# A change to a kernel

A Trainium2 kernel in raw Bass. Each change is traced through the code before it is run; then its result is given, and at the end why.

## The inputs

From the reference program:

~~~python
D_MODEL = 1024
BATCH = 1
SEQ = 512
DEPTH = 1
HEAD_DIM = 64
MOBA_HEADS = 8
MOBA_WIDTH = MOBA_HEADS * HEAD_DIM
MOBA_BLOCK = 256
MOBA_TOPK = 3
MOBA_Q_BLOCK = 64
ALIBI_MAX = 8.0
GLA_HEADS = 4
GLA_DK = 64
GLA_DV = 128
GLA_KEY_WIDTH = GLA_HEADS * GLA_DK
GLA_VAL_WIDTH = GLA_HEADS * GLA_DV
GLA_GATE_RANK = 16
GLA_GATE_TAU = 16.0
GLA_CHUNK = 64
MIX_WIDTH = MOBA_WIDTH + GLA_VAL_WIDTH
PROJ_WIDTH = 3 * MOBA_WIDTH + 2 * GLA_KEY_WIDTH + 2 * GLA_VAL_WIDTH + GLA_GATE_RANK
N_EXPERTS = 32
TOP_K = 4
D_EXPERT = D_MODEL
SWIGLU_ALPHA = 1.702
SWIGLU_LIMIT = 7.0
MOE_ROW_BLOCK = 128
PLE_DIM = 256
EPS = 1e-6
kernel_name = 'hybrid_moba_gla_moe_ple'
_drawn_inputs = setup_inputs
def setup_inputs(seed: int = 0) -> dict:
    key = jax.random.key(seed)
    ks = jax.random.split(key, 19)
    L = DEPTH
    def nrm(k, shape, scale):
        return jax.random.normal(k, shape, jnp.float32) * scale
    return {
        'x': nrm(ks[0], (BATCH, SEQ, D_MODEL), 1.0),
        'p': nrm(ks[1], (DEPTH, BATCH, SEQ, PLE_DIM), 1.0),
        'g_mix': 1.0 + nrm(ks[2], (L, D_MODEL), 0.01),
        'w_in': nrm(ks[3], (L, D_MODEL, PROJ_WIDTH), D_MODEL ** -0.5),
        'w_gla_gate': nrm(ks[4], (L, GLA_GATE_RANK, GLA_KEY_WIDTH), GLA_GATE_RANK ** -0.5),
        'b_gla_gate': nrm(ks[5], (L, GLA_KEY_WIDTH), 0.1),
        'g_gla_norm': 1.0 + nrm(ks[6], (L, GLA_DV), 0.01),
        'w_out': nrm(ks[7], (L, MIX_WIDTH, D_MODEL), MIX_WIDTH ** -0.5),
        'g_ffn': 1.0 + nrm(ks[8], (L, D_MODEL), 0.01),
        'w_router': nrm(ks[9], (L, D_MODEL, N_EXPERTS), D_MODEL ** -0.5),
        'b_router': nrm(ks[10], (L, N_EXPERTS), 0.01),
        'w1': nrm(ks[11], (L, N_EXPERTS, D_MODEL, 2 * D_EXPERT), D_MODEL ** -0.5),
        'b1': nrm(ks[12], (L, N_EXPERTS, 2 * D_EXPERT), 0.01),
        'w2': nrm(ks[13], (L, N_EXPERTS, D_EXPERT, D_MODEL), D_EXPERT ** -0.5),
        'b2': nrm(ks[14], (L, N_EXPERTS, D_MODEL), 0.01),
        'w_ple_gate': nrm(ks[15], (L, D_MODEL, D_MODEL), D_MODEL ** -0.5),
        'w_ple_proj': nrm(ks[16], (L, PLE_DIM, D_MODEL), PLE_DIM ** -0.5),
        'g_ple': 1.0 + nrm(ks[17], (L, D_MODEL), 0.01),
        'g_final': 1.0 + nrm(ks[18], (D_MODEL,), 0.01),
    }
def setup_inputs(seed=0):
    import zlib
    import numpy as np
    out = dict(_drawn_inputs(seed))
    spreads = {}
    factors = {'g_gla_norm': 12.562,
     'b1': 25.215,
     'b2': 96.544,
     'g_ple': 200.0,
     'g_final': 199.029,
     'g_mix': 2.981,
     'g_ffn': 11.529,
     'b_router': 13.264}
    for name, (base, spread) in spreads.items():
        noise = np.random.default_rng([zlib.crc32(name.encode()), seed]).standard_normal(out[name].shape)
        drawn = base * np.exp(spread * noise) if base else spread * noise
        out[name] = __import__('jax').numpy.asarray(drawn.astype(out[name].dtype))
    for name, factor in factors.items():
        out[name] = (out[name] * factor).astype(out[name].dtype)
    return out
~~~

## The kernel

This version passes the check below. Parts that the changes do not touch are left out, as marked.

~~~python
from contextlib import ExitStack
import concourse.bass as bass
from concourse import mybir
F32 = mybir.dt.float32
I32 = mybir.dt.int32
U32 = mybir.dt.uint32
U8 = mybir.dt.uint8
F32R = mybir.dt.float32r
ALU = mybir.AluOpType
ACT = mybir.ActivationFunctionType
AX = mybir.AxisListType
P = 128
SEQ = 512
D = 1024
NT = SEQ // P
NC = D // P
# ... lines 17 to 20 left out
RANK = 16
TAU = 16.0
NE = 32
# ... lines 24 to 30 stand in the diff
MAXFULL = (SEQ - 1) // CAP
LIMIT = 7.0
# ... lines 33 to 35 left out
NK = 12
STRIP = 32
# ... lines 38 to 47 stand in the diff
    with ctx:
        def sb(name, shape, dt=F32):
# ... lines 50 to 52 left out
        f_rows = nc.dram_tensor("f_rows", (SEQ, D), F32, kind="Internal").ap()
        def scope(*shapes):
            with ExitStack() as held_here:
                return [held_here.enter_context(nc.sbuf_tensor(name, shape, dt)) for name, shape, dt in shapes]
# ... lines 57 to 63 stand in the diff
            for s in shape:
                n *= s
            v = W[:, at:at + n]
# ... lines 67 to 69 left out
        xs = in_w(4096, NT, D)
# ... lines 71 to 82 left out
        gffn = W[:, 22528:23552]
        H = sb("H", [P, NT, D])
# ... lines 85 to 91 left out
        before = sb("before", [P, P])
# ... lines 93 to 130 left out
        slot_gate = sb("slot_gate", [P, 2 * NBLK])
# ... lines 132 to 144 left out
        _, wagh, wagl, _, PWl = scope(("skip1", [P, 3712], F32), ("wagh", [P, NC, RANK], F32R), ("wagl", [P, NC, RANK], F32R),
# ... lines 146 to 163 left out
        key, rnk, pos, off = (M[:, a:a + NE] for a in (3584, 3616, 3648, 3680))
        cmp3 = M[:, 2560:2560 + NE * NE].rearrange("p (b e) -> p b e", b=NE)
        oh_tok = M[:, 4640:5152].rearrange("p (a e) -> p a e", e=NE)
        BB, HID, selS, OH, _, BBS, HIDT, tok_rows, _, T1, T2, XG, XT, SIG, _, sel = scope(
# ... lines 168 to 171 left out
            ("XG", [CAP, D], F32), ("XT", [P, NC, CAP], F32), ("SIG", [P, NQ, 256], F32),
            ("skip6", [P, 8192], F32), ("sel", [P, P], F32R))
        def w_slot(k):
            return W[:, k * 2048:(k + 1) * 2048]
        TL, = scope(("TL", [P, 9728], F32))
# ... lines 177 to 183 stand in the diff
        slot_tok, GT = gst[0:CAP, :], gst[CAP:P, :]
        ps = ctx.enter_context(nc.psum_tensor("ps", [P, 8, 512], F32))
# ... lines 186 to 195 left out
        w_in_s = [sem(f"w_slot_in{k}") for k in range(NK)]
# ... lines 197 to 268 left out
        pp_out = sem("pp_out")
        ple_scaled = sem("ple_scaled")
# ... lines 271 to 278 left out
        w1_used = sem("w1_used")
        w2_used = sem("w2_used")
# ... lines 281 to 291 left out
        comb_added = sem("comb_added")
        count_ready = sem("count_ready")
        gate_hi_out = sem("gate_hi_out")
# ... lines 295 to 298 left out
        slot_gates_out = sem("slot_gates_out")
# ... lines 300 to 306 left out
        y_tile_out = sem("y_tile_out")
        gple_in = sem("gple_in")
        gfin_in = sem("gfin_in")
        gate_split = sem("gate_split")
# ... lines 311 to 324 left out
        GRP_GATE = 9
        GRP = {"qk_g": 11, "v_g": 15, "q": 19, "k": 23, "ktok": 27, "r": 29, "v": 33}
# ... lines 327 to 333 stand in the diff
        dbase = [0, 128, 384, 768]
# ... lines 335 to 351 stand in the diff
                sp.wait_ge(w1_used, (b - 1) * NC + (k + 1))
                load_chunk(sp, k, e)
        def load_w2(sp, b, e):
            for j in range(4):
                sp.wait_ge(w2_used, (b - 1) * 4 + (j + 1))
                load_chunk(sp, NC + j, e)
        def load_gate(sp, g):
            sp.dma_start(w_slot(g).rearrange("p (c n) -> p c n", c=2),
                         w_ple_gate[0, 256 * g:256 * (g + 1), :].rearrange("(c p) n -> p c n", p=P)).then_inc(w_in_s[g], 16)
        def tail_parts(t):
            return [(0, D)] if t < NT - 1 else [(0, 512), (512, D)]
        def extra_count(eng):
            return eng.value_load(tab[0:1, NBLK:NBLK + 1], min_val=0, max_val=NEXTRA)
        block = ctx.enter_context(nc.Block())
        @block.sync
        def _(sp):
# ... lines 368 to 412 left out
            load_chunk(sp, 11, 0)
# ... lines 414 to 418 left out
            with sp.Fori(0, n + (NE - 2)) as i:
                b = i + 2
                before_e = sp.value_load(tab[0:1, bass.ds(b - 1, 1)], min_val=0, max_val=NE - 1)
                e = sp.value_load(tab[0:1, bass.ds(b, 1)], min_val=0, max_val=NE - 1)
# ... lines 423 to 432 stand in the diff
                sp.wait_ge(o_ready, t + 1)
                sp.dma_start(out[0, t * P:(t + 1) * P, :], OUTB[:, t % 2]).then_inc(o_stored[t % 2], 16)
# ... lines 435 to 437 left out
        def _(pool):
            made = [0]
            def link(ins):
                made[0] += 1
                ins.then_inc(pool_step, 1)
                pool.wait_ge(pool_step, made[0])
# ... lines 444 to 497 left out
            def gather(b):
# ... lines 499 to 501 left out
                pool.indirect_dma_start(XG[0:rows], None, f_rows,
                                        bass.IndirectOffsetOnAxis(ap=row_of[0:rows, b:b + 1].bitcast(U32), axis=0),
# ... lines 504 to 508 left out
            def ple_rstd(t):
                pool.wait_ge(pp_ss, t + 1)
                link(pool.tensor_scalar(ss[:, 5:6], ss[:, 7:8], 1.0 / D, EPS, ALU.mult, ALU.add))
                pool.tensor_tensor(rstd[:, 5:6], ss[:, 5:6], mhalf[:, 0:1], ALU.pow).then_inc(pp_rs, 1)
                pool.wait_ge(pp_rs, t + 1)
            pool.memset(selS[:].bitcast(F32), 0.0).then_inc(pair_ready, 1)
            gather(1)
            ple_rstd(0)
            pool.wait_ge(slot_gates, 1)
            pool.iota(tok_rows[:], [[1, SEQ]], base=-SEQ, channel_multiplier=0, allow_small_or_imprecise_dtypes=True).then_inc(tok_row_ready, 1)
            def scale_ple(i):
                t, w = i // GPARTS, D // GPARTS
# ... lines 521 to 527 stand in the diff
                    pool.wait_ge(tab_ready, 1)
# ... lines 529 to 540 stand in the diff
        @block.scalar
        def _(act):
# ... lines 543 to 550 left out
            act.activation(wagh[:], wag[:], ACT.Copy).then_inc(wag_hi, 1)
            act.wait_ge(turned_out, 1)
            for g in range(NC):
                act.wait_ge(proj, g + 1)
                act.activation(aTh[:, g], ps[:, g], ACT.Copy, scale=vc[:, g:g + 1]).then_inc(proj_out, 1)
            def upper(i):
                act.wait_ge(wst_in[0], 16 * (i + 1))
                for k in range(4):
                    if i == 0:
                        act.wait_ge(xs_ready, NT)
                    elif k < 3:
# ... lines 562 to 564 left out
                    act.activation(PWh[:, 2 * k:2 * k + 2], wst[:, 0, 2 * k:2 * k + 2], ACT.Copy).then_inc(p_hi, 1)
                    if i == 0 and k == 2:
                        evac(GRP_AG, agT)
            def evac(g, dst, scale=1.0):
                act.wait_ge(proj, g + 1)
                act.activation(dst, ps[0:dst.shape[0], g % 4], ACT.Copy, scale=scale).then_inc(proj_out, 1)
# ... lines 571 to 602 left out
            for hp in range(2):
                act.wait_ge(proj, GRP["ktok"] + hp + 1)
                act.activation(ktok[:, :, hp * P:(hp + 1) * P], ps[:, (GRP["ktok"] + hp) % 4].rearrange("p (t f) -> p t f", t=NT),
                               ACT.Copy).then_inc(proj_out, 1)
            for t in range(NT):
# ... lines 608 to 615 left out
                act.activation(rg[:, t], ps[:, g % 4], ACT.Copy).then_inc(sig_r, 1)
# ... lines 617 to 621 left out
            def late_values(t):
                act.wait_ge(proj, GRP["v"] + t + 1)
                act.activation(v_[:, t], ps[:, LATE_BANK[t]], ACT.Copy).then_inc(proj_out, 1)
# ... lines 625 to 629 left out
            def pt_copy(u):
# ... lines 631 to 634 left out
                act.activation(PTs[:, u % 2, 0:n], ps[:, 6 + u % 2, 0:n], ACT.Copy).then_inc(pt_out, 1)
# ... lines 636 to 643 left out
            for t in range(NT):
# ... lines 645 to 664 left out
                act.activation(actT[:, 0:4, t * P:(t + 1) * P], ps[:, 0].rearrange("p (c q) -> p c q", c=4), ACT.Copy).then_inc(tm_out, 1)
# ... lines 666 to 670 left out
            act.activation(BB[:], b1raw, ACT.Copy).then_inc(bb_hi, 1)
# ... lines 672 to 677 left out
            def ple_square(t):
                act.wait_ge(pp_done, t + 1)
                act.activation(pleo[:, t], ple_rows(t), ACT.Square, accum_out=ss[:, 7:8]).then_inc(pp_ss, 1)
            def ple_scale(t):
                act.wait_ge(pp_rs, t + 1)
                act.activation(pleo[:, t], ple_rows(t), ACT.Copy, scale=rstd[:, 5:6]).then_inc(pp_out, 1)
            def choose_bias(b, small, first=False, second=False):
# ... lines 685 to 692 left out
                act.activation(dst[0:2 * NE, 0:rows], pair[0:2 * NE, bass.ds(b, 1)].to_broadcast([2 * NE, rows]), ACT.Copy).then_inc(sel_ready, 1)
                act.activation(dst[2 * NE:P, rows:P], pair[2 * NE:P, bass.ds(b, 1)].to_broadcast([2 * NE, P - rows]), ACT.Copy).then_inc(sel_ready, 1)
# ... lines 695 to 698 left out
            def hidden_out(b, small):
                if small:
                    act.wait_ge(th_done, b * 2 + 2)
                    four = ps[:, 7].rearrange("p (f q) -> p f q", f=4)
                    act.activation(HIDT[:, 0:4, 0:SMALL], four[:, :, 0:SMALL], ACT.Copy).then_inc(hid_out6, 1)
                    act.activation(HIDT[:, 4:8, 0:SMALL], four[:, :, SMALL:P], ACT.Copy).then_inc(hid_out7, 1)
# ... lines 705 to 708 left out
                act.activation(HIDT[:, 6:8, 2 * STRIP:CAP], six[:, :, CAP:P], ACT.Copy).then_inc(hid_out6, 1)
                act.wait_ge(th_done, b * 2 + 2)
                act.activation(HIDT[:, 0:4, :], ps[:, 7].rearrange("p (f q) -> p f q", f=4)[:, :, 0:CAP], ACT.Copy)
                act.activation(HIDT[:, 6:8, 0:2 * STRIP].rearrange("p s (g t) -> p g s t", g=2),
                               ps[:, 7].rearrange("p (g s q) -> p g s q", g=2, s=2)[:, :, :, CAP:P], ACT.Copy).then_inc(hid_out7, 1)
            def store_y(b, small, first=False):
# ... lines 715 to 717 left out
                act.activation(gcol[0:rows], slot_gate[0:rows, bass.ds(b, 1)], ACT.Copy).then_inc(gcol_ready, 1)
                act.wait_ge(gcol_ready, b + 1)
                act.wait_ge(w2_used, b * 4 + 4)
                if not first:
                    act.wait_ge(comb_done, b * 4)
                if small:
                    act.activation(YH[:, 0:512], ps[:, 3], ACT.Copy, scale=gcol[:]).then_inc(y_hi, 1)
# ... lines 725 to 727 left out
            def expert_block(b, last, this, next, ple=None, second=False):
                choose_bias(b + 1, next, second=second)
                if second:
                    act.wait_ge(bb_ready, 2)
                    act.wait_ge(gd_ready, 1)
                    act.activation(BBS[0:2 * NE], BB[0:2 * NE, 0:2].bitcast(F32), ACT.Copy)
                    act.activation(BBS[2 * NE:P, 0], BB[0:2 * NE, 2].bitcast(F32), ACT.Copy)
                    act.activation(BBS[2 * NE:P, 1], BB[2 * NE:P, 0].bitcast(F32), ACT.Copy).then_inc(bb_ready, 1)
                if ple is not None:
                    ple_square(ple)
                    ple_scale(ple)
                sigmoid(b, this)
                hidden_out(b, this)
                store_y(b - 1, last, second)
            choose_bias(0, False, True)
            for i, (bank, c0, c1) in enumerate(((5, 0, 5), (6, 5, NC))):
                act.wait_ge(xt_done, i + 1)
                act.activation(XT[:, c0:c1], ps[:, bank, 0:(c1 - c0) * CAP].rearrange("p (c j) -> p c j", j=CAP), ACT.Copy).then_inc(xt_out, 1)
# ... lines 746 to 748 left out
            ple_square(0)
            ple_scale(0)
# ... lines 751 to 783 stand in the diff
                    if t >= 2 and i == 0:
                        act.wait_ge(o_stored[t % 2], 16 * (t // 2))
                    act.activation(OUTB[:, t % 2, lo:hi], H[:, t, lo:hi], ACT.Square, accum_out=sst[:, t + i:t + i + 1]).then_inc(h3_ss, 1)
            def h2_turned(t):
                for i in range(2):
                    act.wait_ge(h2t_done, 2 * t + i + 1)
                    if t >= 2:
# ... lines 791 to 797 stand in the diff
                a = 4 - 2 * (t % 2)
# ... lines 799 to 807 left out
        def _(pe):
# ... lines 809 to 835 left out
            for i, (name, _) in enumerate(CH):
                if name == "r":
# ... lines 838 to 845 left out
                    for c in range(7):
                        t, r = c // 2, GC * (c % 2)
                        bank, at = 4 + c % 2 + 2 * (t // 2), 256 * (t % 2)
# ... lines 849 to 882 left out
            def mix_out(t, n, c):
                last_tile = t == NT - 1
                first_c, last_c = (4, 3) if last_tile and n == 0 else (0, NC - 1)
                bank = 5 - n if last_tile else 3
# ... lines 887 to 1034 left out
            def ple_tile(t, parts=(0, 1)):
                if t >= 2:
                    pe.wait_ge(pp_out, t)
                for n in parts:
                    for c in range(2):
                        last = pe.matmul(ps[:, PLE_BANKS[t][n]], pT[:, c, t * P:(t + 1) * P], wpp[:, c, n * 512:(n + 1) * 512],
                                         start=(c == 0), stop=(c == 1))
                if parts[-1] == 1:
                    last.then_inc(pp_done, 1)
# ... lines 1044 to 1048 left out
            def turn_gates():
                pe.wait_ge(gd_ready, 1)
                pe.wait_ge(pp_out, 1)
# ... lines 1052 to 1054 left out
            def turn_x(b, wait_six):
                pe.wait_ge(xg_in, b * 16 + 16)
                for c in range(NC):
                    bank, at = X_PLACE[c]
# ... lines 1059 to 1063 left out
            def add_b1(b, small, first=False, third=False):
# ... lines 1065 to 1071 left out
                for r in range(2 if small else NQ):
                    if small:
# ... lines 1074 to 1077 left out
            def w1_chunk(b, k, small):
                pe.wait_ge(w_in_s[k], b * 16 + 16)
                if k == 0:
                    pe.wait_ge(xt_out, b * 2 + 2)
                for r in range(2 if small else NQ):
                    for q in range(4):
                        g, n = strip_small(r, q) if small else strip(r, q)
                        last = pe.matmul(ps[STRIP * q:STRIP * (q + 1), r], XT[:, k, STRIP * g:STRIP * (g + 1)],
                                         w_slot(k)[:, n * 512:(n + 1) * 512], start=False, stop=(k == NC - 1))
                last.then_inc(w1_used, 1)
            def w2_chunk(b, j, small, first=False, final=False):
                pe.wait_ge(w_in_s[NC + j], b * 16 + 16)
                if j == 0:
                    pe.wait_ge(hid_out6, b + 1)
                    pe.wait_ge(hid_out7, b + 1)
                    if first:
                        pe.wait_ge(gt_out, 1)
                        pe.wait_ge(pp_out, 1)
                    elif final:
                        pe.wait_ge(y_hi, b)
# ... lines 1098 to 1110 stand in the diff
                        bank, at = Y_PLACE[r]
# ... lines 1112 to 1118 stand in the diff
                flat = HID[:].rearrange("p r n -> p (r n)")
                pe.wait_ge(hid_ready, b + 1)
                if small:
# ... lines 1122 to 1127 left out
                pe.wait_ge(xt_out, 4 if first else b * 2 + 2)
                for i, f in enumerate((4, 5, 0, 1, 2, 3)):
# ... lines 1130 to 1147 stand in the diff
                        rows, cols = (slice(h * SMALL, (h + 1) * SMALL), slice(0, 512)) if small else (slice(0, CAP), slice(h * 512, (h + 1) * 512))
                        last = pe.matmul(ps[:, bank + h], OH[rows, to], y[rows, cols], start=(m == 0), stop=(m == 1))
                last.then_inc(comb_done, 1)
            def expert_block(b, last, this, ple=None, older=None):
# ... lines 1152 to 1161 stand in the diff
                if ple is not None:
                    pe.wait_ge(pp_out, ple + 1)
                turn_hidden(b, this)
                turn_x(b + 1, not this)
            pe.wait_ge(pt2_out, 2)
            pe.wait_ge(lg_out, NT)
            ple_tile(0, (0,))
# ... lines 1169 to 1174 left out
            ple_tile(0, (1,))
# ... lines 1176 to 1183 left out
                    turn_gates()
            for j in range(4):
# ... lines 1186 to 1202 stand in the diff
                if j == 0:
                    pe.wait_ge(lin_clip, n + NE)
                elif j == 1:
                    pe.wait_ge(xt_out, (n + NE) * 2 + 2)
# ... lines 1207 to 1212 stand in the diff
                        pe.wait_ge(last_out, 3)
                        pe.wait_ge(comb_added, (n + (NE - 1)) * 4)
                    last = pe.matmul(ps[:, Y_BANK[t] + i], gst[:, t * P:(t + 1) * P], rows_b2[:, i * 512:(i + 1) * 512], start=True, stop=True)
                last.then_inc(y_tile, 1)
            pe.wait_ge(slot_tok_ready, 1)
            for t in range(2):
                last_rows_tile(t)
            def turn_h2(t):
                pe.wait_ge(y_tile_out, t + 1)
                for i in range(2):
                    if t >= 1:
                        pe.wait_ge(h2l_out, 2 * t - 1 + i)
                    for c in range(4):
# ... lines 1226 to 1256 stand in the diff
        def _(dve):
            made = [0]
            def link(ins):
                made[0] += 1
                ins.then_inc(dve_step, 1)
                dve.wait_ge(dve_step, made[0])
            def mean(i, src):
                return dve.tensor_scalar(ss[:, i:i + 1], src, 1.0 / D, EPS, ALU.mult, ALU.add)
# ... lines 1265 to 1288 left out
            dve.memset(pair[:, NBLK:NTAB], 0.0).then_inc(pair_ready, 1)
# ... lines 1290 to 1322 left out
            for c in range(7):
                bank, at = 4 + c % 2 + 2 * (c // 4), 256 * ((c // 2) % 2)
                if c >= 1:
                    dve.wait_ge(st_ready, 2 * c)
                for hp in range(2):
                    dve.scalar_tensor_tensor(out=st[:, c + 1, hp], in0=st[:, c, hp], scalar=eG[:, hp, c * GC + GC - 1:c * GC + GC],
                                             in1=ps[:, bank, at + hp * P:at + (hp + 1) * P], op0=ALU.mult, op1=ALU.add).then_inc(st_ready, 1)
# ... lines 1330 to 1335 left out
            def add_mix(t, n, bank=3):
# ... lines 1337 to 1339 left out
                dve.tensor_tensor(H[:, t, n * 512:(n + 1) * 512], H[:, t, n * 512:(n + 1) * 512], ps[:, bank], ALU.add).then_inc(h_ready, 1)
# ... lines 1341 to 1406 left out
            def clamp(b, small, first=False):
                nq = 2 if small else NQ
                dve.wait_ge(w1_used, b * NC + NC)
# ... lines 1410 to 1424 left out
            def x_out(b, small):
                rows = SMALL if small else CAP
                for i, (bank, c0, c1) in enumerate(((5, 0, 5), (6, 5, NC))):
                    dve.wait_ge(xt_done, b * 2 + (i + 1))
                    dve.tensor_copy(XT[:, c0:c1, 0:rows],
                                    ps[:, bank, 0:(c1 - c0) * CAP].rearrange("p (c j) -> p c j", j=CAP)[:, :, 0:rows]).then_inc(xt_out, 1)
            def y_strips(out_sem):
                for r in range(NQ):
                    bank, at = Y_PLACE[r]
                    ins = dve.tensor_copy(YR[STRIP * r:STRIP * (r + 1), 768:D], ps[CAP:P, bank, at:at + 256])
                    if out_sem is y_moved or r == NQ - 1:
                        ins.then_inc(out_sem, 1)
            def split_y(b, small, first=False):
# ... lines 1438 to 1444 stand in the diff
                dve.tensor_copy(gcol2[0:rows], slot_gate[0:rows].rearrange("p (h b) -> p h b", h=2)[:, :, bass.ds(b, 1)]).then_inc(y_moved, 1)
                dve.wait_ge(y_moved, b * 6 + 1)
                dve.tensor_scalar(OH[0:rows], tok_rows[0:rows], gcol2[0:rows, 1:2], None, ALU.is_equal).then_inc(y_moved, 5 if small else 1)
                dve.wait_ge(w2_used, b * 4 + 4)
                if small:
# ... lines 1450 to 1455 left out
                dve.tensor_scalar(YH[0:CAP, 768:D], YR[:, 768:D], gcol2[0:CAP, 0:1], None, ALU.mult).then_inc(y_moved, 1)
                dve.wait_ge(y_moved, b * 6 + 6)
                dve.scalar_tensor_tensor(out=YL[0:CAP, 768:D], in0=YR[:, 768:D], scalar=gcol2[0:CAP, 0:1], in1=YH[0:CAP, 768:D].bitcast(F32),
                                         op0=ALU.mult, op1=ALU.subtract)
                dve.wait_ge(y_hi, b + 1)
# ... lines 1461 to 1473 stand in the diff
                split_y(b - 1, last, second)
# ... lines 1475 to 1477 left out
            def experts_of(t0, t1):
                a = slice(t0 * TOPK, t1 * TOPK)
# ... lines 1480 to 1483 left out
            def token_rows(t0, t1):
                for t in range(t0, t1):
                    a = slice(t * TOPK, (t + 1) * TOPK)
                    ins = dve.tensor_scalar(oh_tok[:, a], oh[:, a], tok[:, t:t + 1], None, ALU.mult)
                link(ins)
            def ranks(t0, t1, src):
                for t in range(t0, t1):
                    a = slice(t * TOPK, (t + 1) * TOPK)
                    ins = dve.tensor_tensor(prod[:, a], oh[:, a], src[:, t:t + 1].to_broadcast([P, TOPK, NE]), ALU.mult)
                link(ins)
                a = slice(t0 * TOPK, t1 * TOPK)
# ... lines 1495 to 1529 left out
            def rows_from(sums, dst):
                link(dve.tensor_scalar(none[:, 0:dst.shape[1]], sums, 0.0, tok[0:CAP, NT:NT + 1], ALU.is_equal, ALU.mult))
                return dve.scalar_tensor_tensor(out=dst, in0=sums, scalar=float(SEQ), in1=none[:, 0:dst.shape[1]], op0=ALU.add, op1=ALU.add)
# ... lines 1533 to 1538 left out
            for i in range(2):
                rows = slice((2 * i + 1) * NE, (2 * i + 2) * NE)
# ... lines 1541 to 1547 left out
            link(dve.scalar_tensor_tensor(out=key, in0=cnt[:], scalar=float(NE), in1=it_b[:, 0:NE], op0=ALU.mult, op1=ALU.add))
            link(dve.tensor_scalar(key[:, 0:2], it_b[:, 0:2], -100.0, None, ALU.add))
# ... lines 1550 to 1558 stand in the diff
            link(dve.tensor_scalar(off, off, float(CAP - SMALL), None, ALU.mult))
            link(dve.tensor_tensor(key, cnt[:], off, ALU.add))
# ... lines 1561 to 1565 left out
            link(dve.tensor_tensor(xbase[:], xbase[:], pos, ALU.subtract))
            link(dve.tensor_scalar(xbase[:], xbase[:], float(NE - 1), None, ALU.add))
            link(dve.tensor_tensor(xcmp, it_b[:, 0:NEXTRA].unsqueeze(2).to_broadcast([P, NEXTRA, NE]),
                                   xend[:].unsqueeze(1).to_broadcast([P, NEXTRA, NE]), ALU.is_ge))
            link(dve.tensor_reduce(tabf[:, NE:NBLK], xcmp, AX.X, ALU.add))
            link(dve.tensor_tensor(cmp3, it_b[:, 0:NE].unsqueeze(2).to_broadcast([P, NE, NE]), pos.unsqueeze(1).to_broadcast([P, NE, NE]),
# ... lines 1572 to 1574 left out
            link(dve.tensor_scalar(tabf[:, NE:NBLK], tabf[:, NE:NBLK], float(NE - 1), None, ALU.min))
            link(dve.tensor_scalar(tabf[:, NBLK:NBLK + 1], xend[:, NE - 1:NE], 0.0, None, ALU.add))
            dve.tensor_copy(tab[:], tabf[0:1, :]).then_inc(count_ready, 1)
            dve.tensor_scalar(pair[:, 2:NBLK], tabf[:, 2:NBLK], own[:, 0:1], None, ALU.is_equal).then_inc(pair_ready, 1)
            link(dve.tensor_tensor(Jm, Jm, off.unsqueeze(1).to_broadcast([P, NT, NE]), ALU.add))
# ... lines 1580 to 1587 left out
            link(dve.tensor_tensor(Jm, Jm, off.unsqueeze(1).to_broadcast([P, NT, NE]), ALU.subtract))
# ... lines 1589 to 1599 left out
            link(dve.tensor_tensor(tables[:, :, 0:NBLK], it_b[:, 0:NBLK].unsqueeze(1).to_broadcast([P, A, NBLK]),
                                   Bs[:].unsqueeze(2).to_broadcast([P, A, NBLK]), ALU.is_equal))
            for t in range(NT):
                a = slice(t * TOPK, (t + 1) * TOPK)
                pr = dve.tensor_scalar(tables[:, a, NBLK:2 * NBLK], tables[:, a, 0:NBLK], tok[:, t:t + 1], None, ALU.mult)
            link(pr)
            link(dve.tensor_tensor(tables[:, :, 0:NBLK], tables[:, :, 0:NBLK], gates.to_broadcast([P, A, NBLK]), ALU.mult))
            dve.tensor_tensor(ohJ, it_j[:].unsqueeze(1).to_broadcast([P, A, CAP]), Js[:].unsqueeze(2).to_broadcast([P, A, CAP]),
                              ALU.is_equal).then_inc(gate_oh, 1)
# ... lines 1609 to 1615 stand in the diff
            n = extra_count(dve)
            dve.tensor_copy(last_slot[:, 0:1], slot_gate[0:CAP, bass.ds(n + (NBLK + NE - 1), 1)]).then_inc(last_ready, 1)
            dve.tensor_copy(last_slot[:, 1:2], slot_gate[0:CAP, bass.ds(n + (NE - 1), 1)]).then_inc(last_ready, 1)
            dve.wait_ge(tok_row_ready, 1)
            dve.wait_ge(last_ready, 2)
            dve.tensor_scalar(slot_tok, tok_rows[0:CAP], last_slot[:, 0:1], last_slot[:, 1:2], ALU.is_equal, ALU.mult).then_inc(slot_tok_ready, 1)
# ... lines 1622 to 1633 stand in the diff
            def add_last(t):
                dve.wait_ge(y_tile, t + 1)
                ins = dve.tensor_tensor(H[:, t], H[:, t], ps[:, Y_BANK[t]:Y_BANK[t] + 2].rearrange("p a n -> p (a n)"), ALU.add)
                ins.then_inc(y_tile_out, 1)
            def rest_h2(t):
                for i in range(2):
                    dve.wait_ge(h2h_out, 2 * t + i + 1)
                    dve.tensor_tensor(h2Tl[:, t % 2, 4 * i:4 * i + 4], ps[:, 6 + i].rearrange("p (c q) -> p c q", c=4),
                                      h2Th[:, t % 2, 4 * i:4 * i + 4].bitcast(F32), ALU.subtract).then_inc(h2l_out, 1)
# ... lines 1643 to 1650 stand in the diff
                dve.wait_ge(h3_ss, t + 1)
                if t < NT - 1:
                    mean(6, sst[:, t:t + 1]).then_inc(h3_ms, 1)
                else:
                    link(mean(7, sst[:, t:t + 1]))
                    dve.wait_ge(h3_ss, t + 2)
                    dve.scalar_tensor_tensor(out=ss[:, 6:7], in0=sst[:, t + 1:t + 2], scalar=1.0 / D, in1=ss[:, 7:8],
# ... lines 1658 to 1661 left out
                dve.scalar_tensor_tensor(out=OUTB[:, t % 2], in0=H[:, t], scalar=rstd[:, 6:7], in1=gfin, op0=ALU.mult,
# ... lines 1663 to 1679 stand in the diff
            for t in range(NT):
# ... lines 1681 to 1684 left out
_INS = ['x', 'p', 'g_mix', 'w_in', 'w_gla_gate', 'b_gla_gate', 'g_gla_norm', 'w_out', 'g_ffn', 'w_router', 'b_router',
        'w1', 'b1', 'w2', 'b2', 'w_ple_gate', 'w_ple_proj', 'g_ple', 'g_final']
# ... lines 1687 to 1704 left out
~~~

## The check

Each version is built for the chip and then run in the instruction-level simulator with its race detector on. The run must end, and the outputs must be finite and agree with the reference within bounds. A version can fail by a data race, a semaphore race, a deadlock, NaN or inf, wrong values, a read of memory that it has not written, or a refusal by the build. The simulator fills memory that was never written with NaN and refuses most reads of bytes that still belong to an earlier tile.

## Change 1, to the kernel above

~~~diff
--- before.py
+++ after.py
@@ -24,7 +24,8 @@
 TOPK = 4
 CAP = 96
 SMALL = 64
-NSMALL = 14
+NSMALL = 15
+LAST_SMALL = 28
 NEXTRA = 23
 NBLK = NE + NEXTRA
 NTAB = NBLK + 1
@@ -38,10 +39,10 @@
 NQ = CAP // STRIP
 PLE = 256
 GPARTS = 4
-COMB_AT = (1, 3, 4, 6)
-PLE_BLOCK = {2: 1, 3: 2, 4: 3}
+COMB_AT = {2: (0, 1), 5: (2, 3)}
+PLE_BLOCK = {2: 1, 3: 2}
 def is_small(b):
-    return 2 <= b <= 2 * NSMALL and b % 2 == 0
+    return b == 3 or (2 <= b <= LAST_SMALL and b % 2 == 0)
 def hybrid_layer(nc, x, p, g_mix, w_in, w_gla_gate, b_gla_gate, g_gla_norm, w_out, g_ffn, w_router, b_router,
                  w1, b1, w2, b2, w_ple_gate, w_ple_proj, g_ple, g_final, out):
     ctx = ExitStack()
@@ -57,7 +58,7 @@
         aTl, _, PWh, aTh = scope(("aTl", [P, NC, SEQ], F32R), ("skip0", [P, 24576 - NC * SEQ], F32),
                                  ("PWh", [P, NC, 512], F32R), ("aTh", [P, NC, SEQ], F32R))
         _, YH, YL = scope(("skip9", [P, 29696], F32), ("YH", [P, D], F32R), ("YL", [P, D], F32R))
-        GLO, GHI = scope(("GLO", [P, 4, 2048], F32R), ("GHI", [P, 4, 2048], F32R))
+        GLO, _, GHI = scope(("GLO", [P, 4, 2048], F32R), ("skip3", [P, 8192], F32), ("GHI", [P, 4, 2048], F32R))
         W = sb("W", [P, 24576])
         def in_w(at, *shape):
             n = 1
@@ -177,7 +178,7 @@
         _, h2Th, h2Tl = scope(("skip8", [P, 4096], F32), ("h2Th", [P, 2, NC, P], F32R), ("h2Tl", [P, 2, NC, P], F32R))
         SG = TL[:, 0:2048].rearrange("p (b n) -> p b n", b=2)
         OUTB = TL[:, 2048:4096].rearrange("p (b n) -> p b n", b=2)
-        gfin = W[:, 16384:16384 + D]
+        gfin = W[:, 8192:8192 + D]
         actf = actT[:].rearrange("p c n -> p (c n)")
         gple = actf[:, 0:D]
         rows_b2 = actf[:, 3 * D:4 * D]
@@ -327,7 +328,8 @@
         LATE_BANK = {2: 3, 3: 2}
         LATE_STEPS = [(2, 0, 8), (2, 8, 24), (3, 0, 12), (3, 12, 24)]
         NGRP = 37
-        Y_BANK = [6, 0, 2, 0]
+        Y_BANK = [6, 2, 0, 0]
+        COMB_BANK = [3, 5, 3, 5]
         LAST_COMB = [0, 5, 0, 5]
         TURN_BANK = [2, 1]
         slope = [2.0 ** (-8.0 * (h + 1) / MH) for h in range(MH)]
@@ -335,17 +337,17 @@
         X_PLACE = [(5, c * CAP) if c < 5 else (6, (c - 5) * CAP) for c in range(NC)]
         HID_PLACE = {4: (6, 0), 5: (6, P), 0: (7, 0), 1: (7, P), 2: (7, 2 * P), 3: (7, 3 * P)}
         Y_PLACE = [(3, 0), (3, 256), (4, 0)]
-        PLE_BANKS = [(3, 4), (5, 6), (5, 6), (5, 6)]
+        PLE_BANKS = [(3, 4), (5, 6), (5, 6), (0, 1)]
         def strip(r, q):
             return (q, r) if q < NQ else (r, NQ)
         def strip_small(r, q):
             return q % 2, r + 2 * (q // 2)
-        def load_chunk(sp, k, e):
+        def load_chunk(sp, k, e, at=None):
             if k < NC:
                 sp.dma_start(w_slot(k), w1[0, bass.ds(e, 1), P * k:P * (k + 1), :].rearrange("o p n -> p (o n)")).then_inc(w_in_s[k], 16)
             else:
                 f = 256 * (k - NC)
-                sp.dma_start(w_slot(k).rearrange("p (c n) -> p c n", c=2),
+                sp.dma_start(w_slot(k if at is None else at).rearrange("p (c n) -> p c n", c=2),
                              w2[0, bass.ds(e, 1), f:f + 256, :].rearrange("o (p c) n -> p (o c) n", c=2)).then_inc(w_in_s[k], 16)
         def load_w1(sp, b, e):
             for k in range(NC):
@@ -423,10 +425,12 @@
                 load_w1(sp, b, e)
                 load_w2(sp, b - 1, before_e)
             last_e = sp.value_load(tab[0:1, bass.ds(n + (NE - 1), 1)], min_val=0, max_val=NE - 1)
-            load_w2(sp, n + (NE - 1), last_e)
             for g in range(4):
                 sp.wait_ge(w1_used, (n + (NE - 1)) * NC + (g + 1))
                 load_gate(sp, g)
+            for j in range(4):
+                sp.wait_ge(w1_used, (n + (NE - 1)) * NC + (4 + j + 1))
+                load_chunk(sp, NC + j, last_e, 4 + j)
             sp.wait_ge(w2_used, (n + (NE - 1)) * 4 + 1)
             sp.dma_start(gfin, g_final.partition_broadcast(P)).then_inc(gfin_in, 16)
             for t in range(NT):
@@ -521,7 +525,8 @@
                 n = slice((i % GPARTS) * w, (i % GPARTS + 1) * w)
                 if i == 0:
                     pool.wait_ge(gple_in, 16)
-                    pool.wait_ge(pp_out, NT)
+                if i % GPARTS == 0:
+                    pool.wait_ge(pp_out, t + 1)
                 pool.tensor_tensor(pleo[:, t, n], pleo[:, t, n], gple[:, n], ALU.mult).then_inc(ple_scaled, 1)
             for b in range(NE - 1):
                 if b == 0:
@@ -529,12 +534,15 @@
                 gather(b + 2)
                 if b + 1 in PLE_BLOCK:
                     ple_rstd(PLE_BLOCK[b + 1])
-                if 5 <= b < 5 + GPARTS * NT:
+                if 5 <= b < 5 + GPARTS * (NT - 1):
                     scale_ple(b - 5)
             n = extra_count(pool)
             for i in range(NEXTRA):
                 with pool.If(n > i):
                     gather(NE + 1 + i)
+            ple_rstd(NT - 1)
+            for i in range(GPARTS * (NT - 1), GPARTS * NT):
+                scale_ple(i)
             for t in range(NT):
                 pool.wait_ge(h3_ms, t + 1)
                 pool.tensor_tensor(rstd[:, 6:7], ss[:, 6:7], mhalf[:, 0:1], ALU.pow).then_inc(h3_rs, 1)
@@ -751,33 +759,33 @@
             act.wait_ge(slot_gates, 1)
             act.activation(slot_gate[0:CAP], ps[0:CAP, 7, 0:2 * NBLK], ACT.Copy).then_inc(slot_gates_out, 1)
             act.wait_ge(slot_gates_out, 1)
-            act.activation(slot_gate[SMALL:P].rearrange("p (h b) -> p h b", h=2)[:, :, 2:2 * NSMALL + 1:2],
-                           ps[0:SMALL, 7, 0:2 * NBLK].rearrange("p (h b) -> p h b", h=2)[:, :, 2:2 * NSMALL + 1:2],
-                           ACT.Copy).then_inc(slot_gates_out, 1)
+            for c in (slice(2, LAST_SMALL + 1, 2), slice(3, 4)):
+                act.activation(slot_gate[SMALL:P].rearrange("p (h b) -> p h b", h=2)[:, :, c],
+                               ps[0:SMALL, 7, 0:2 * NBLK].rearrange("p (h b) -> p h b", h=2)[:, :, c],
+                               ACT.Copy).then_inc(slot_gates_out, 1)
             hidden_out(0, False)
             act.wait_ge(gt_done, 1)
             act.activation(GT, ps[CAP:P, 3], ACT.Copy).then_inc(gt_out, 1)
-            act.wait_ge(slot_gates_out, 2)
+            act.wait_ge(slot_gates_out, 3)
             expert_block(1, False, False, True, second=True)
             for b in range(2, 5):
-                expert_block(b, is_small(b - 1), is_small(b), is_small(b + 1), PLE_BLOCK[b])
-            with act.Fori(0, NSMALL - 2) as i:
+                expert_block(b, is_small(b - 1), is_small(b), is_small(b + 1), PLE_BLOCK.get(b))
+            with act.Fori(0, LAST_SMALL // 2 - 2) as i:
                 expert_block(i * 2 + 5, True, False, True)
                 expert_block(i * 2 + 6, False, True, False)
-            expert_block(2 * NSMALL + 1, True, False, False)
+            expert_block(LAST_SMALL + 1, True, False, False)
             act.wait_ge(count_ready, 1)
             n = extra_count(act)
-            with act.Fori(0, n + (NE - 2 * NSMALL - 2)) as i:
-                expert_block(i + (2 * NSMALL + 2), False, False, False)
+            with act.Fori(0, n + (NE - LAST_SMALL - 2)) as i:
+                expert_block(i + (LAST_SMALL + 2), False, False, False)
             act.wait_ge(w1_used, (n + NE) * NC)
+            act.wait_ge(w2_used, (n + (NE - 1)) * 4)
+            for g in range(4):
+                act.wait_ge(w_in_s[g], (n + NE) * 16 + 16)
+                act.activation(GHI[:, g], w_slot(g), ACT.Copy).then_inc(gate_hi_out, 1)
             act.wait_ge(w2_used, (n + NE) * 4)
             act.activation(YR[:, 0:512], ps[0:CAP, 3], ACT.Copy).then_inc(last_out, 1)
             act.activation(YR[:, 512:768], ps[0:CAP, 4, 0:256], ACT.Copy).then_inc(last_out, 1)
-            def gate_hi(g):
-                act.wait_ge(w_in_s[g], (n + NE) * 16 + 16)
-                act.activation(GHI[:, g], w_slot(g), ACT.Copy).then_inc(gate_hi_out, 1)
-            for g in range(3):
-                gate_hi(g)
             def tail_norm(t):
                 for i, (lo, hi) in enumerate(tail_parts(t)):
                     act.wait_ge(h3_ready, t + i + 1)
@@ -791,7 +799,8 @@
                         act.wait_ge(gm_done, 2 * (t - 1))
                     act.activation(h2Th[:, t % 2, 4 * i:4 * i + 4], ps[:, 6 + i].rearrange("p (c q) -> p c q", c=4), ACT.Copy).then_inc(h2h_out, 1)
             h2_turned(0)
-            gate_hi(3)
+            ple_square(NT - 1)
+            ple_scale(NT - 1)
             for t in range(NT):
                 if t < NT - 1:
                     h2_turned(t + 1)
@@ -1098,13 +1107,14 @@
                         pe.wait_ge(y_lo, b)
                     else:
                         pe.wait_ge(comb_added, b * 4)
+                w2j = w_slot(4 + j if final else NC + j)
                 for ff in range(2):
                     f = 2 * j + ff
                     if small:
                         for q in range(4):
                             g, half = q % 2, q // 2
                             last = pe.matmul(ps[STRIP * q:STRIP * (q + 1), 3], HIDT[:, f, STRIP * g:STRIP * (g + 1)],
-                                             w_slot(NC + j)[:, ff * 1024 + half * 512:ff * 1024 + (half + 1) * 512],
+                                             w2j[:, ff * 1024 + half * 512:ff * 1024 + (half + 1) * 512],
                                              start=(f == 0), stop=(f == NC - 1))
                         continue
                     for r in range(NQ):
@@ -1112,7 +1122,7 @@
                         for q in range(4):
                             g, n = strip(r, q)
                             last = pe.matmul(ps[STRIP * q:STRIP * (q + 1), bank, at:at + 256], HIDT[:, f, STRIP * g:STRIP * (g + 1)],
-                                             w_slot(NC + j)[:, ff * 1024 + n * 256:ff * 1024 + (n + 1) * 256],
+                                             w2j[:, ff * 1024 + n * 256:ff * 1024 + (n + 1) * 256],
                                              start=(f == 0 and at == 0), stop=(f == NC - 1 and r > 0))
                 last.then_inc(w2_used, 1)
             def turn_hidden(b, small, first=False):
@@ -1130,18 +1140,18 @@
                     bank, at = HID_PLACE[f]
                     if i == 2:
                         if first:
-                            pe.wait_ge(slot_gates_out, 2)
+                            pe.wait_ge(slot_gates_out, 3)
                         else:
                             pe.wait_ge(hid_out7, b)
                     last = pe.transpose(ps[:, bank, at:at + P], flat[:, f * P:(f + 1) * P], ident[:])
                     if i in (1, 5):
                         last.then_inc(th_done, 1)
-            def combine(b, small, t, bank=3):
+            def combine(b, small, t, bank):
                 if t == 0:
                     pe.wait_ge(y_hi, b + 1)
                     pe.wait_ge(y_lo, b + 1)
-                elif bank == 3:
-                    pe.wait_ge(comb_added, b * 4 + t)
+                elif t >= 2 and bank == COMB_BANK[t]:
+                    pe.wait_ge(comb_added, b * 4 + (t - 1))
                 to = slice(t * P, (t + 1) * P)
                 for m, y in enumerate((YH, YL)):
                     for h in range(2):
@@ -1152,10 +1162,13 @@
                 add_b1(b, this, third=(ple == 1))
                 for k in range(NC):
                     w1_chunk(b, k, this)
-                    if k in COMB_AT:
-                        combine(b - 2, this if older is None else older, COMB_AT.index(k))
+                    for t in COMB_AT.get(k, ()):
+                        if ple is not None and t == 3:
+                            pe.wait_ge(pp_out, ple + 1)
+                        combine(b - 2, this if older is None else older, t, COMB_BANK[t])
                     if ple is not None and k == 3:
                         pe.wait_ge(hid_out6, b)
+                        pe.wait_ge(comb_added, (b - 2) * 4 + 2)
                         ple_tile(ple)
                 for j in range(4):
                     w2_chunk(b - 1, j, last)
@@ -1186,17 +1199,17 @@
                 w2_chunk(0, j, False, True)
             turn_hidden(1, False)
             turn_x(2, True)
-            for b in range(2, 5):
-                expert_block(b, is_small(b - 1), is_small(b), PLE_BLOCK[b], is_small(b - 2))
-            with pe.Fori(0, NSMALL - 2) as i:
-                expert_block(i * 2 + 5, True, False)
-                expert_block(i * 2 + 6, False, True)
-            expert_block(2 * NSMALL + 1, True, False)
-            expert_block(2 * NSMALL + 2, False, False, older=True)
+            for b in range(2, 7):
+                expert_block(b, is_small(b - 1), is_small(b), PLE_BLOCK.get(b), is_small(b - 2))
+            with pe.Fori(0, LAST_SMALL // 2 - 3) as i:
+                expert_block(i * 2 + 7, True, False)
+                expert_block(i * 2 + 8, False, True)
+            expert_block(LAST_SMALL + 1, True, False)
+            expert_block(LAST_SMALL + 2, False, False, older=True)
             pe.wait_ge(count_ready, 1)
             n = extra_count(pe)
-            with pe.Fori(0, n + (NE - 2 * NSMALL - 3)) as i:
-                expert_block(i + (2 * NSMALL + 3), False, False)
+            with pe.Fori(0, n + (NE - LAST_SMALL - 3)) as i:
+                expert_block(i + (LAST_SMALL + 3), False, False)
             pe.wait_ge(b2_in, 16)
             for j in range(4):
                 w2_chunk(n + (NE - 1), j, False, final=True)
@@ -1207,6 +1220,8 @@
                 else:
                     pe.wait_ge(comb_added, (n + (NE - 2)) * 4 + (j - 1))
                 combine(n + (NE - 2), False, j, LAST_COMB[j])
+            pe.wait_ge(comb_added, (n + (NE - 2)) * 4 + 3)
+            ple_tile(NT - 1, (0,))
             def last_rows_tile(t):
                 for i in range(2):
                     if t == 0:
@@ -1226,31 +1241,27 @@
                         last = pe.transpose(ps[:, 6 + i, c * P:(c + 1) * P], H[:, t, (4 * i + c) * P:(4 * i + c + 1) * P], ident[:])
                     last.then_inc(h2t_done, 1)
             turn_h2(0)
-            last_rows_tile(2)
+            ple_tile(NT - 1, (1,))
             for t in range(NT):
                 if t == 1:
-                    pe.wait_ge(y_tile_out, 2)
+                    pe.wait_ge(y_tile_out, 3)
                     last_rows_tile(3)
-                    pe.wait_ge(y_tile_out, 3)
                 pe.wait_ge(h2l_out, 2 * t + 2)
                 if t >= 2:
                     pe.wait_ge(gm_sig, t - 1)
                 for i in range(2):
-                    if t == 0 and i == 0:
-                        terms = [(c, ht, GHI) for c in range(NC) for ht in (h2Th, h2Tl)] + [(c, h2Th, GLO) for c in range(NC)]
-                    else:
-                        terms = [(c, ht, gw) for c in range(NC) for ht, gw in ((h2Th, GHI), (h2Th, GLO), (h2Tl, GHI))]
+                    terms = [(c, ht, gw) for c in range(NC) for ht, gw in ((h2Th, GHI), (h2Th, GLO), (h2Tl, GHI))]
                     for m, (c, ht, gw) in enumerate(terms):
                         g = c // 2
-                        if t == 0 and i == 0 and c % 2 == 0:
-                            if gw is GLO:
-                                pe.wait_ge(gate_split, g + 1)
-                            elif ht is h2Th:
-                                pe.wait_ge(gate_hi_out, g + 1)
+                        if t == 0 and i == 0 and m % 6 == 0:
+                            pe.wait_ge(gate_split, g + 1)
                         at = (c % 2) * D + i * 512
                         last = pe.matmul(ps[:, 4 - 2 * (t % 2) + i], ht[:, t % 2, c], gw[:, g, at:at + 512],
                                          start=(m == 0), stop=(m == 3 * NC - 1))
                     last.then_inc(gm_done, 1)
+                    if t == 0 and i == 0:
+                        pe.wait_ge(pp_out, NT)
+                        last_rows_tile(2)
                     if i == 0 and t < NT - 1:
                         turn_h2(t + 1)
         @block.vector
@@ -1438,7 +1449,7 @@
                 rows = P if small else CAP
                 if first:
                     dve.wait_ge(gt_done, 1)
-                    dve.wait_ge(slot_gates_out, 2)
+                    dve.wait_ge(slot_gates_out, 3)
                 else:
                     dve.wait_ge(y_lo, b)
                     dve.wait_ge(comb_done, b * 4)
@@ -1461,13 +1472,13 @@
                 dve.scalar_tensor_tensor(out=YL[0:CAP, 0:768], in0=ps[0:CAP, 3:5].rearrange("p a n -> p (a n)")[:, 0:768],
                                          scalar=gcol2[0:CAP, 0:1], in1=YH[0:CAP, 0:768].bitcast(F32),
                                          op0=ALU.mult, op1=ALU.subtract).then_inc(y_lo, 1)
-            def add_combined(b, t, bank=3):
+            def add_combined(b, t, bank):
                 dve.wait_ge(comb_done, b * 4 + (t + 1))
                 dve.tensor_tensor(H[:, t], H[:, t], ps[:, bank:bank + 2].rearrange("p a n -> p (a n)"), ALU.add).then_inc(comb_added, 1)
             def expert_block(b, last, this, next, second=False):
                 if not second:
                     for t in range(NT):
-                        add_combined(b - 2, t)
+                        add_combined(b - 2, t, COMB_BANK[t])
                 clamp(b, this)
                 swiglu(b, this)
                 x_out(b + 1, next)
@@ -1550,9 +1561,9 @@
             link(dve.tensor_tensor(cmp3, key.unsqueeze(2).to_broadcast([P, NE, NE]), key.unsqueeze(1).to_broadcast([P, NE, NE]), ALU.is_gt))
             link(dve.tensor_reduce(rnk, cmp3, AX.X, ALU.add))
             link(dve.tensor_scalar(off, rnk, float(NSMALL + 2) - 0.5, None, ALU.is_ge))
-            link(dve.tensor_scalar(pos, rnk, 2.0, -2.0, ALU.mult, ALU.add))
+            link(dve.tensor_scalar(pos, rnk, 2.0, -4.0, ALU.mult, ALU.add))
             link(dve.tensor_tensor(pos, pos, rnk, ALU.max))
-            link(dve.scalar_tensor_tensor(out=pos, in0=off, scalar=-float(2 * NSMALL - 1), in1=pos, op0=ALU.mult, op1=ALU.add))
+            link(dve.scalar_tensor_tensor(out=pos, in0=off, scalar=-25.0, in1=pos, op0=ALU.mult, op1=ALU.add))
             link(dve.tensor_scalar(key, rnk, float(NE - 1) - 0.5, -3.0, ALU.is_ge, ALU.mult))
             link(dve.tensor_tensor(pos, pos, key, ALU.add))
             link(dve.scalar_tensor_tensor(out=off, in0=rnk, scalar=1.5, in1=off, op0=ALU.is_ge, op1=ALU.subtract))
@@ -1609,7 +1620,7 @@
             swiglu(0, False, True)
             link(dve.tensor_tensor(prod, oh, gates.to_broadcast([P, A, NE]), ALU.mult))
             dve.tensor_reduce(Gd, prod.rearrange("p (t k) e -> p t e k", k=TOPK), AX.X, ALU.add).then_inc(gd_ready, 1)
-            dve.wait_ge(slot_gates_out, 2)
+            dve.wait_ge(slot_gates_out, 3)
             rows_from(slot_gate[0:CAP, NBLK + 2:2 * NBLK], row_of[:, 2:NBLK]).then_inc(tab_ready, 1)
             dve.wait_ge(tab_ready, 1)
             dve.wait_ge(count_ready, 1)
@@ -1622,12 +1633,12 @@
             expert_block(1, False, False, True, True)
             for b in range(2, 5):
                 expert_block(b, is_small(b - 1), is_small(b), is_small(b + 1))
-            with dve.Fori(0, NSMALL - 2) as i:
+            with dve.Fori(0, LAST_SMALL // 2 - 2) as i:
                 expert_block(i * 2 + 5, True, False, True)
                 expert_block(i * 2 + 6, False, True, False)
-            expert_block(2 * NSMALL + 1, True, False, False)
-            with dve.Fori(0, n + (NE - 2 * NSMALL - 2)) as i:
-                expert_block(i + (2 * NSMALL + 2), False, False, False)
+            expert_block(LAST_SMALL + 1, True, False, False)
+            with dve.Fori(0, n + (NE - LAST_SMALL - 2)) as i:
+                expert_block(i + (LAST_SMALL + 2), False, False, False)
             def gate_lo(g):
                 dve.wait_ge(gate_hi_out, g + 1)
                 dve.tensor_tensor(GLO[:, g], w_slot(g), GHI[:, g].bitcast(F32), ALU.subtract).then_inc(gate_split, 1)
@@ -1643,8 +1654,7 @@
             def tail(t):
                 for i, (lo, hi) in enumerate(tail_parts(t)):
                     dve.wait_ge(gm_sig, t + i + 1)
-                    if t == 0:
-                        dve.wait_ge(ple_scaled, GPARTS * NT)
+                    dve.wait_ge(ple_scaled, GPARTS * (t + 1))
                     link(dve.tensor_tensor(SG[:, t % 2, lo:hi], SG[:, t % 2, lo:hi], pleo[:, t, lo:hi], ALU.mult))
                     dve.tensor_tensor(H[:, t, lo:hi], H[:, t, lo:hi], SG[:, t % 2, lo:hi], ALU.add).then_inc(h3_ready, 1)
             def last_norm(t):
@@ -1663,17 +1673,14 @@
                                          op1=ALU.mult).then_inc(o_ready, 1)
             for t in range(NT):
                 add_combined(n + (NE - 2), t, LAST_COMB[t])
+                gate_lo(t)
             dve.wait_ge(w2_used, (n + NE) * 4)
             dve.wait_ge(y_lo, n + (NE - 1))
             y_strips(last_out)
-            gate_lo(0)
             dve.wait_ge(comb_added, (n + (NE - 1)) * 4)
             add_last(0)
-            gate_lo(1)
+            add_last(1)
             rest_h2(0)
-            gate_lo(2)
-            gate_lo(3)
-            add_last(1)
             rest_h2(1)
             for t in range(2, NT):
                 add_last(t)
~~~

### Trace

1. Hunks in order.
- Constants: NSMALL 15, LAST_SMALL 28, COMB_AT a dict, PLE_BLOCK without tile 3, and block 3 small.
- GHI moves by 8192 words. gfin moves to W[8192:9216].
- Y_BANK, COMB_BANK and PLE_BANKS[3]=(0,1).
- load_chunk gains `at`. The last w2 goes to slots 4..7, after the gate loads.
- Pool: scale_ple waits per tile, and tile 3 moves to the tail.
- ScalarE: slot_gates_out counts 3, loop bounds change, gate_hi comes earlier, and PLE tile 3 is in the tail.
- TensorE: w2j, combine banks and waits, loops, ple_tile(3) in two parts, last_rows order, and gate terms.
- VectorE: slot_gates_out 3, COMB_BANK, the position formula, loops, ple_scaled per tile, and gate_lo order.

2. Is the position map still a permutation? pos = max(r, 2r-4), minus 25 for r ≥ 16.5, minus 3 for r = 31. Ranks 0..4 give 0,1,2,3,4. Rank 5 gives 6 and rank 16 gives 28. Rank 17 gives 34-4-25=5, rank 28 gives 27, rank 29 gives 29, rank 30 gives 31, and rank 31 gives 33-3=30. All of 0..31 occur once. Ranks 2..16 (15 of them) land on {2,3,4,6,...,28}, exactly `is_small`. `off` ends as 1 for ranks 2..16, so the 32-row shortening hits the same experts. Overflow goes to extra blocks as before.

3. Loops. ScalarE and VectorE: Python 2..4, then Fori(0,12) covers 5..28, block 29, then n+2 blocks 30..n+31. TensorE: 2..6, Fori(0,11) covers 7..28, then 29, 30, then n+1 blocks 31..n+31. `older` matters at b=5 (combines small block 3) and b=4; both are Python blocks with `is_small(b - 2)`. At b=7 block 5 is large, as is `this`. Block 29 combines large 27, and block 30 has older=True for 28. At b=5 the other engines pass last=True, and block 4 is small. Kinds agree.

4. slot_gate. The first copy fills rows 0..95, then after `wait_ge(slot_gates_out, 1)` two copies put columns 2,4..28 and 3 into rows 64..127, for both halves. The view is [64,2,14] and then [64,2,1], fp32, PSUM to SBUF on ScalarE: legal. Increments total 3, and all four printed waits on 2 became 3. The two later copies touch disjoint columns.

5. Combine in banks 5 and 6. At block b, k=2: t=0 writes 3,4 and t=1 writes 5,6. Are 5,6 free? XT of block b sat there, and k=0 waits `xt_out, b * 2 + 2`. Hidden rows of a large b-1 used bank 6, and turn_x(b) was given wait_six; a small b-1 is read by ScalarE from bank 7 only. t=2 waits comb_added (b-2)*4+1 and t=3 waits +2, which frees banks 3,4 and 5,6 respectively. Then w2_chunk(b-1) j=0 waits (b-1)*4, all four additions, before y overwrites 3,4 and before turn_hidden(b) and turn_x(b+1) write 5,6.

6. PLE at b=2, tile 1. k=3 waits hid_out6 2 and comb_added 2 (t=1 has been added), then writes 5,6. At k=5, t=2 uses 3,4; t=3 first waits pp_out 2. Can that cycle? ScalarE runs choose_bias(3), then ple_square(1), which needs pp_done 2, already issued. Pool runs ple_rstd(1) after gather(3), whose XG is freed by turn_x(2) in block 1. So it advances unless choose_bias(b+1) waits on a late w1 count; its waits are left out. At b=3 tile 2 waits pp_out 3 in the same way. b=4 has no tile, via `.get`.

7. Two adjacent small blocks (2,3 and 3,4) reuse selS without a large block between. Large neighbours 30,31 already reuse the other selector each block. The guarding lines of choose_bias and add_b1 are left out. That stays open at modest weight. The small hidden_out increments both hid_out6 and hid_out7, and y_moved gets 6 for either kind, so counters stay aligned.

8. Weight memory. GLO starts where W starts: the scopes close before W is allocated, and the old layout placed GLO on slots 0..3. GHI is now 16384..24575, slots 8..11. Slots 8..11 were last loaded for block n+30, and ScalarE waits `w2_used, (n + (NE - 1)) * 4`, meaning blocks 0..n+30 were consumed. The last w2 goes to slots 4..7 after w1_used (n+31)*8+5+j, so each w1 chunk there has been read. It increments w_in_s[8+j], on which w2_chunk waits, and w2j names 4+j. gfin overwrites slot 4 after w2_used (n+31)*4+1, the final chunk 0. Gate loads into 0..3 wait w1 chunks 0..3. No overlap remains.

9. Tail ordering. ScalarE makes four GHI copies before the last y copies; they need the gate loads only. VectorE alternates add_combined(t) and gate_lo(t). TensorE j=2 needs addition 1 and j=3 needs addition 2, after gate_lo(0), which needs GHI 0. The `GHI` copies do not need the final w2, and its loads wait only for `w1_used`, so no cycle. In combine, t=3 with bank 5 matches COMB_BANK and repeats the caller's wait +2, harmlessly. TensorE then waits +3, which frees banks 0,1 from t=2, and writes PLE tile 3 part 0 in bank 0.

10. last_rows_tile(0) waits last_out 3 and all additions, then writes 6,7. Tile 1 writes 2,3: bank 3 was evacuated by last_out, and bank 2's w1 results went out before hid_ready of the last block. turn_h2(0) waits y_tile_out 1. ple_tile part 1 writes bank 1 and brings pp_done to 4. ScalarE squares and scales after h2_turned(0). Pool has left its gathers and raises to the power. pp_out reaches 4.

11. TensorE t=0 needs h2l_out 2: VectorE does add_last 0 and 1 (both y tiles issued), then rest_h2(0), whose ScalarE copies precede the PLE work. The gate terms change g every six; m%6==0 waits gate_split g+1, which covers GHI too. Banks 4,5 are free. Next pp_out 4 precedes last_rows_tile(2) in 0,1; turn_h2(1) needs y_tile_out 2. VectorE rest_h2(1) follows, then add_last(2). At t=1 `wait_ge(y_tile_out, 3)` precedes tile 3 in 0,1 and frees 2,3 for the gate product. No cycle and no bank overlap.

12. Pool scaling: b=5..16 gives 12 parts, tiles 0..2, each tile waiting pp_out t+1; the tail gives 4 more. tail(t) waits 4(t+1), at most 16. Could gple's load depend on pp_out 4? It must arrive before Pool's b=5 in a queue that was already live before, but its issue line is left out. ss[:,7] is rewritten by mean(7) only in last_norm(3), after ple_scaled 16.

13. Does ple_tile(3) still find pT and wpp? They were last read in block 4 and are now read in the tail. Part 1 runs after h2Th may be written. Their allocation is left out, and so is where b2 or gple might overlay them beyond actf[0:D] and actf[3D:4D]. Printed tail buffers occupy TL[0:8192), which the expert blocks' buffers share in part. No printed line shows an overlap.

14. Weighing: every printed count, bank and slot closes. The riskiest new access is GHI over slots 8..11, closed by `act.wait_ge(w2_used, (n + (NE - 1)) * 4)`. The remaining risks are the lifetime of `pT` and `wpp` and the `selS` reuse, both in unseen lines. The forecast is a pass.

Verdict before the run: it passes the check (chance of passing: 73 in 100).

### Result

The version failed with a semaphore race.

~~~text
SemaphoreRace: PE (I-5335) waits for semaphore $122 w_slot_in8 >= 496, which can be met by SP (I-244) (incremented it to 496) and also by SP (I-313) (incremented it to 512): on hardware the wait may pass after either.
~~~

## Trying a fix

With n = 0, PE's wait for w_slot_in8 at 496 is `w2_chunk(30, 0)`: 30*16+16. I-244 is SP's load for block 30, which brings the count to 496; I-313 is its load for the last block, 31, which brings it to 512. The old `load_w2(sp, n + (NE - 1), last_e)` waited for `w2_used` of block 30, so came after PE's wait. The moved `load_chunk(sp, NC + j, last_e, 4 + j)` waits only for `w1_used` of block 31, which PE signals before `w2_chunk(b - 1, j, last)`. Issue order does not order the two DMAs' increments. The slip holds for all four j. A repair must order the last load after the previous load's full count. A wait on `w2_used` would also do, but would give up the early load.

~~~diff
--- before.py
+++ after.py
@@ -431,4 +431,5 @@
             for j in range(4):
                 sp.wait_ge(w1_used, (n + (NE - 1)) * NC + (4 + j + 1))
+                sp.wait_ge(w_in_s[NC + j], (n + (NE - 1)) * 16)
                 load_chunk(sp, NC + j, last_e, 4 + j)
             sp.wait_ge(w2_used, (n + (NE - 1)) * 4 + 1)
~~~

Blocks 0 to n+30 bring each w2 semaphore to (n+31)*16, so SP's new wait is met by loads already issued, whose own waits need only block n+29. No cycle arises. The last increments then follow every increment that PE's wait counts, on all four semaphores. The final wait, 16 higher, is unchanged. What remains is a fault hidden behind this one: the unprinted lifetimes of `pT` and `wpp` in the tail, or the selector reuse. Chance of passing: 77 in 100.

The patched version passed the check.

The pass shows that this wait removes the reported race and that no second fault hid behind it in the simulator; the patched version was not run on a chip. It cures the fault: each previous w2 load is fully counted before the last load on its semaphore is issued, and the `w1_used` release stays. The try's sentence that a repair must order the last load after the previous load's full count is too strict: a semaphore of its own for the last load, with TensorE's final wait on it, would do without that order. The added wait gives up having both loads of one semaphore in flight. The four waits were not tested singly.

## Why change 1 failed

A wait for at least a count that is to show that a DMA has landed is safe from a later DMA's increment on that semaphore that it does not count only if that increment is ordered after the wait, or after the increments that the wait counted. The old `w2_used` wait gave the first order; the patch gives the second. A chip could be harmed: the Trainium skill's DMA page says that two DMAs in flight on one semaphore can fill a count before the earlier has landed, so TensorE could read slot 8 stale (not run).

The trace in hindsight. Step 8 went wrong. It noted that the load "increments w_in_s[8+j], on which w2_chunk waits" and checked that the bytes of slots 4..7 were free. It never asked whether the previous increment of the same semaphore had been waited for before the new load was issued.

The order could be read from printed lines: writing both loads' counts beside the order of `w1_chunk` and `w2_chunk(b - 1, j, last)` shows them possibly outstanding at one wait. No step listed the `w2_used` wait of the removed `load_w2` call as lost.

Step 14's claim that every printed count closes is false for the same reason, and its remaining risks, the life of `pT` and `wpp` and the reuse of `selS`, are not what failed. Step 3 also has a slip without effect: among TensorE's Python blocks 2 to 6 `older` differs from `this` at b = 2, 3 and 5, not at b = 4, where blocks 4 and 2 are both small. Step 9 has another: ScalarE's `GHI` copies do not need the gate loads only, since they also stand behind its waits for `w1_used` through block n+31 and `w2_used` through block n+30. It has no effect either, because neither wait needs the final w2.

To carry over. When a DMA is given an earlier release, for instance because it moves to another buffer, check that it is still ordered after the consumer's wait for the previous DMA on the same semaphore, or after that DMA's full count. Free destination bytes do not show that.
